# A change to a kernel

A Trainium2 kernel in raw Bass. Each change is traced through the code before it is run; then its result is given, and at the end why.

## The inputs

From the reference program:

~~~python
D_MODEL = 2048
BATCH = 1
SEQ = 256
DEPTH = 1
N_BRANCH = 4
BRANCH_WIDTH = D_MODEL // 4
LRU_WIDTH = BRANCH_WIDTH
LRU_BLOCKS = 8
LRU_BLOCK_DIM = LRU_WIDTH // LRU_BLOCKS
LRU_CONV = 4
LRU_C = 8.0
POOL_WIDTH = BRANCH_WIDTH
POOL_WINDOWS = (2, 4, 8, 16)
POOL_GROUPS = 4
POOL_GROUP_DIM = POOL_WIDTH // POOL_GROUPS
SCONV_WIDTH = BRANCH_WIDTH
SCONV_K = 3
ATTN_HEADS = 8
HEAD_DIM = BRANCH_WIDTH // ATTN_HEADS
ATTN_WIDTH = ATTN_HEADS * HEAD_DIM
Q_BLOCK = 128
D_FF = 4 * D_MODEL
EPS = 1e-6
IN_SIZES = (LRU_WIDTH, POOL_WIDTH, 3 * SCONV_WIDTH, 3 * ATTN_WIDTH, ATTN_HEADS, N_BRANCH * D_MODEL)
N_IN = sum(IN_SIZES)
MIX_WIDTH = D_MODEL // 2
N_BRANCHES = 3
CHUNK = 128
GM_WIDTH = MIX_WIDTH
GM_GROUP_CH = 128
GM_GROUPS = GM_WIDTH // GM_GROUP_CH
S5_WIDTH = MIX_WIDTH
S5_GROUP_CH = 16
S5_GROUPS = S5_WIDTH // S5_GROUP_CH
S5_STATE = 64
DT_MIN = 1e-3
DT_MAX = 1e-1
SB_WIDTH = MIX_WIDTH
SB_HEAD_DIM = 128
SB_HEADS = SB_WIDTH // SB_HEAD_DIM
SB_BLOCK = 128
def setup_inputs(seed=0):
    out = dict(first_inputs(seed))
    for name, value in second_inputs(seed + 1).items():
        if name != "x":
            out[name + "_2"] = value
    return out
def setup_inputs(seed=0):
    import zlib
    import numpy as np
    out = dict(_drawn_inputs(seed))
    spreads = {}
    factors = {'lru_br': 32.478,
     'lru_bi': 22.932,
     'q_norm_g': 4.41,
     'k_norm_g': 4.533,
     'norm1_g_2': 2.731,
     'b_gate_2': 4.159,
     'gm_norm_g_2': 8.0,
     'gm_b_s_2': 3.024,
     's5_lambda_re_2': 64.0,
     's5_lambda_im_2': 64.0,
     's5_log_dt_2': 64.0,
     's5_b_re_2': 64.0,
     's5_b_im_2': 64.0,
     's5_c_re_2': 64.0,
     's5_c_im_2': 64.0,
     's5_b_glu_2': 64.0,
     'norm2_g_2': 5.715}
    for name, (base, spread) in spreads.items():
        noise = np.random.default_rng([zlib.crc32(name.encode()), seed]).standard_normal(out[name].shape)
        drawn = base * np.exp(spread * noise) if base else spread * noise
        out[name] = __import__('jax').numpy.asarray(drawn.astype(out[name].dtype))
    for name, factor in factors.items():
        out[name] = (out[name] * factor).astype(out[name].dtype)
    return out
~~~

## The kernel

This version passes the check below. Parts that the changes do not touch are left out, as marked.

~~~python
import concourse.bass as bass
from concourse import mybir
from contextlib import ExitStack
F32 = mybir.dt.float32
F32R = mybir.dt.float32r
ACT = mybir.ActivationFunctionType
ALU = mybir.AluOpType
AX = mybir.AxisListType.X
P = 128
T = 256
NT = T // P
D = 2048
KD = D // P
CH = 512
UK = 2
NCH = D // CH
FF = 8192
NF = FF // CH
RING = 4
EPS = 1e-6
SL = 1024
NEG = -1.0e30
MODE = "both"
class Steps:
    def __init__(self, gen):
        self.gen = gen
        self.at = next(gen, None)
    def upto(self, p):
        while self.at is not None and self.at <= p:
            self.at = next(self.gen, None)
def build(nc, A, out):
    with ExitStack() as ctx:
# ... lines 33 to 35 left out
        def S(name):
            if name not in sems:
                sems[name] = ctx.enter_context(nc.semaphore(name))
            return sems[name]
# ... lines 40 to 45 left out
        with nc.sbuf_tensor("Z", [P, 2 * NY * T], F32) as Z:
# ... lines 47 to 50 left out
        G = sb("G", [P, 4 * SL])
        NA = 14
        W = sb("W", [P, NA * SL])
# ... lines 54 to 62 left out
        wf = sb("wf", [P, KD, 8])
        wfh = sb("wfh", [P, KD, 8], F32R)
        wfl = sb("wfl", [P, KD, 8], F32R)
        banks = ctx.enter_context(nc.psum_tensor("banks", [P, 8, CH], F32))
        PA = [[banks[:, 2 * b + t, :] for t in range(NT)] for b in range(2)]
        PU = [banks[:, 4 + t, :] for t in range(NT)]
        PT = [banks[:, 6 + t, :] for t in range(NT)]
# ... lines 70 to 77 left out
        s5_d, b_glu, gm_b, even = vA[:, 48:56], vA[:, 56:64], vA[:, 64:72], vA[:, 96:97]
# ... lines 79 to 83 left out
        odd = vec(1)
        nbr = vec(8)
        def slot(t, i, n=1):
            return t[:, SL * i:SL * (i + n)]
# ... lines 88 to 91 left out
        X = tok(slot(W, 0, 4), D)
        XN = tok(slot(W, 4, 4), D)
        GB = slot(W, 8, 2)
# ... lines 95 to 104 left out
        w_in, w_in2 = rows("w_in"), rows("w_in_2")
# ... lines 106 to 111 left out
        FCOL, GATE1, GATE2 = 4096, 4104, 6144
# ... lines 113 to 129 left out
        blocks = {"both": (1, 2), "first": (1,), "second": (2,)}[MODE]
        u0, ts0, down0, find = {}, {}, {}, {}
# ... lines 132 to 150 left out
        evict = {"act": S("acc_read_by_act"), "dve": S("acc_read_by_dve")}
        raw_in = [S(f"raw_in{i}") for i in range(RING)]
        hi_done, lo_done, used = S("whi_ready"), S("wlo_ready"), S("units_multiplied")
        ts_ready, ts_split = S("transposed"), S("transposes_split")
# ... lines 155 to 182 left out
        CT = [slot(Z, 8 + r).rearrange("p (i c) -> p i c", i=8) for r in range(2)]
        GW = slot(G, 3).rearrange("p (g c) -> p g c", g=8)
        BPAD = [slot(W, 4 + r) for r in range(2)]
        CPAD = [slot(W, 9 + r) for r in range(2)]
        BSRC = slot(Z, 10).rearrange("p (r j h) -> p r j h", r=2, j=32)
        CSRC = slot(Z, 4).rearrange("p (r i q) -> p r i q", r=2, i=8)
        GWSRC = slot(Z, 6).rearrange("p (g s) -> p g s", g=8)
        PLO = slot(Z, 11)[:, 0:256].rearrange("p (r k j) -> p r k j", r=2, k=4)
        PHI = slot(W, 13)[:, 768:1024].rearrange("p (r k j) -> p r k j", r=2, k=4)
        D_S, D_C, D_N = (slot(Z, 5)[:, 288 * i:288 * i + 288] for i in range(3))
# ... lines 193 to 205 stand in the diff
        MT_SRC = [(m, i) for m in (CPAD[0], CPAD[1], BPAD[0], BPAD[1], slot(Z, 6)) for i in range(2)]
        MT_DST = [slot(m, j)[:, CH * i:CH * i + CH] for m, j in ((Z, 8), (Z, 9), (Z, 2), (Z, 3), (G, 3)) for i in range(2)]
# ... lines 208 to 217 left out
        def bias_buf(n, k):
            if n == 0:
                return slot(W, 7, 2)[:, CH * k:CH * k + CH]
            return slot(W, 12)[:, CH * ((3 * n + k) % 2):CH * ((3 * n + k) % 2) + CH]
        def end_of(b, ch):
            return ch.u0 + ch.nu - u0[b, "a"]
# ... lines 224 to 230 stand in the diff
            def load(base, i, view):
                if not (isinstance(base, int) and base + i < RING):
# ... lines 233 to 243 stand in the diff
                    load(0, u0[b, "m"] + i, up[:, UK * i:UK * i + UK, 0:CH])
                with sp_.Fori(0, NF - 1) as j:
# ... lines 246 to 253 left out
            for t in range(NT):
                sp_.wait_ge(S("normed"), NT * 2 * NB + t + 1)
                sp_.dma_start(out[0, P * t:P * t + P, :], XN[:, t, :]).then_inc(S("out_written"), 16)
            sp_.wait_ge(S("out_written"), 16 * NT)
        @block.gpsimd
        def _(pool):
            count = [0]
            def chain(ins):
                count[0] += 1
                ins.then_inc(S("pool_chain"), 1)
                pool.wait_ge(S("pool_chain"), count[0])
            tt = nc.gpsimd.tensor_tensor
            gains = [A["norm_mix_g"][0], A["norm_mlp_g"][0], A["norm1_g_2"][0], A["norm2_g_2"][0]]
# ... lines 267 to 274 stand in the diff
            chain(nc.gpsimd.memset(va[96:128, :].rearrange("p (a b c) -> p a b c", b=2, c=16)[:, :, 0, :], 1.0))
            at = 0
# ... lines 277 to 284 left out
            pool.dma_start(vb[0:32, :], A["s5_lambda_re_2"][0].rearrange("(j g) p -> j (g p)", g=2)).then_inc(S("vectors_in"), 16)
            pool.dma_start(vb[32:64, :], A["s5_lambda_im_2"][0].rearrange("(j g) p -> j (g p)", g=2)).then_inc(S("vectors_in"), 16)
            pool.dma_start(ld[64:96, :], A["s5_log_dt_2"][0].rearrange("(j g) -> j g", g=2)).then_inc(S("vectors_in"), 16)
            for m, v in ((ident, 0.0), (UP, 1.0), (NLOW, -1.0), (CM, 0.0), (SM, 0.0), (S01, 1.0)):
                chain(nc.gpsimd.memset(m[:, :], v))
            for m, op, fill, base, step, cm in (
                    (ident, ALU.not_equal, 1.0, 0, -1, 1), (UP, ALU.is_ge, 0.0, 0, 1, -1),
                    (NLOW, ALU.is_ge, 0.0, 0, -1, 1), (CM, ALU.is_ge, NEG, 0, -1, 1),
                    (SM, ALU.is_gt, NEG, 0, 1, -1), (S01, ALU.is_gt, 0.0, 0, 1, -1)):
                chain(nc.gpsimd.affine_select(out=m[:, :], in_=m[:, :], compare_op=op, fill=fill, base=base,
# ... lines 295 to 301 stand in the diff
                bd = BD
                chain(nc.gpsimd.memset(slot(G, 0), 0.0))
                for w, name in enumerate(("lru_wr", "lru_wi")):
                    for half in range(2):
                        pool.dma_start(bd[64 * half:64 * half + 64, w, :, 64 * half:64 * half + 64],
                                       A[name][0].rearrange("(f a) i j -> a i f j", a=2)[half]).then_inc(S("small1_in"), 16)
                pool.dma_start(slot(G, 1)[:, 0:512].rearrange("p (g j) -> p g j", g=4),
                               A["pool_w"][0].rearrange("g i j -> i g j")).then_inc(S("small1_in"), 16)
# ... lines 310 to 315 left out
            def block2():
                pool.wait_ge(S("vA_ready"), 1)
                pool.wait_ge(used, u0[2, "a"])
                bsrc = BSRC
                for r, name in enumerate(("s5_b_re_2", "s5_b_im_2")):
                    pool.dma_start(bsrc[:, r], A[name][0].rearrange("(j g) p h -> (g p) j h", g=2)).then_inc(S("small2_in"), 16)
                csrc = CSRC
                for r, name in enumerate(("s5_c_re_2", "s5_c_im_2")):
                    pool.dma_start(csrc[:, r], A[name][0].rearrange("(i g) h q -> (g h) i q", i=8)).then_inc(S("small2_in"), 16)
                gw = GWSRC
                pool.dma_start(gw, A["gm_w_s_2"][0].rearrange("g t s -> t g s")).then_inc(S("small2_in"), 16)
# ... lines 327 to 389 stand in the diff
            def load_biases(lo, hi):
                for i in range(lo, hi):
                    if i >= 5:
                        g = find[(2, "gate", (i - 2) // 3, (i - 2) % 3)]
                        pool.wait_ge(evict["dve"], g.evicted)
                    load_bias(i // 3, i % 3)
            added = 0
            for bi_, b in enumerate(blocks):
# ... lines 398 to 402 left out
                pool.dma_start(X, XS[bi_ if NB > 1 else 0].rearrange("(t p) n -> p t n", p=P)).then_inc(S("x_in"), 16)
                for n in range(NCH):
                    order = [0, 1, 2, 3] if b == 1 else [2, 0, 1]
                    m = M[:, :, CH * n:CH * n + CH]
                    for k in order[1:]:
                        added += 1
                        pool.wait_ge(evict["dve"], find[(b, "prod", n, k)].evicted)
                        tt(m, m, TMP[added % 2], ALU.add).then_inc(S("tmp_added"), 1)
                        pool.wait_ge(S("tmp_added"), added)
                    if b == 2 and n + 1 < NCH:
                        load_biases(3 * n + 5, min(3 * n + 8, 12))
                pool.wait_ge(ts_split, ts0[b] + 16)
                load_gain(2 * bi_ + 1)
# ... lines 416 to 421 stand in the diff
        @block.scalar
        def _(act):
            st = {"hi": 0, "ts": 0, "norm": 0, "n": 0}
            def chain(ins):
                st["n"] += 1
                ins.then_inc(S("act_chain"), 1)
                act.wait_ge(S("act_chain"), st["n"])
# ... lines 429 to 439 left out
            def norm_scale(need):
                m = st["norm"]
                st["norm"] += 1
                act.wait_ge(*need)
                for t in range(NT):
                    a(XN[:, t, :], X[:, t, :], ACT.Square, accum_out=ss[:, t:t + 1]).then_inc(S("squares"), 1)
                act.wait_ge(S("mean_square"), m + 1)
                a(rs, rs, ACT.Sqrt).then_inc(S("root"), 1)
            def staged(ch, dst, f=ACT.Copy, **kw):
                act.wait_ge(used, ch.u0 + ch.nu)
                for t in range(NT):
                    ins = a(dst[:, t, :], PA[ch.n % 2][t], f, **kw)
                ins.then_inc(evict["act"], 1)
# ... lines 453 to 498 left out
            def copies(b):
                for n, (tag, t, q) in enumerate(TP[b]):
# ... lines 501 to 504 left out
                    scale = 128.0 ** -0.5 if tag[0] == "q" and b == 2 else 1.0
                    a(TDST[b][tag][:, :, P * t:P * t + P], TBANK[b].rearrange("p (f t) -> p f t", t=P),
# ... lines 507 to 513 stand in the diff
                chain(a(LE, LZ, ACT.Abs))
                a(LE, LE, ACT.Exp, scale=-1.0).then_inc(S("z_exp"), 1)
# ... lines 516 to 533 left out
            def pool_sconv():
                for h in range(2):
                    yield PMQ[h] + 2
                    act.wait_ge(S("pool_mm"), h + 1)
                    for g in range(2):
                        ins = a(P_P[:, 2 * h + g, :], PU[1][:, T * g:T * g + T], scale=pscale[:, 2 * h + g:2 * h + g + 1])
                    ins.then_inc(S("pool_scaled"), 1)
                act.wait_ge(S("pool_scaled"), 2)
                a(YH[:, 4:8, :], P_P).then_inc(S("y_hi11"), 1)
                yield 83
                act.wait_ge(S("sconv_ready"), 1)
                a(YH[:, 8:12, :], S_Y).then_inc(S("y_hi12"), 1)
            def attn1():
# ... lines 547 to 551 left out
                for h in range(8):
# ... lines 553 to 562 left out
                    if h >= 2:
                        act.wait_ge(S("attn_mm"), h - 1)
                    a(PTB[h % 2], PT[0][:, 0:3 * P]).then_inc(S("pT_ready"), 1)
                    if h % 2:
                        yield q0 + 8
# ... lines 568 to 585 stand in the diff
                    a(MT_DST[n], PT[1]).then_inc(S("s5_mT_copied"), 1)
                yield S5Q + 74
                act.wait_ge(S("s5_y"), 8)
                a(GS, GS, ACT.Gelu_apprx_tanh).then_inc(S("s5_g"), 1)
                act.wait_ge(S("s5_g"), 1)
                a(YH[:, 8:16, :], GS).then_inc(S("s5_g_hi"), 1)
            def attn2():
                for h in range(8):
                    q0 = HQ2 + 6 * h
                    yield q0 + 2
                    act.wait_ge(S("z_mm"), h + 1)
                    if h:
                        act.wait_ge(S("tri_mm"), h)
                    chain(a(A_E, PT[0][:, 0:384], ACT.Abs))
                    chain(a(A_E, A_E, ACT.Exp, scale=-1.0))
                    a(A_E, A_E, ACT.Ln, bias=1.0).then_inc(S("ln_ready"), 1)
                    yield q0 + 5
                    act.wait_ge(S("tri_mm"), h + 1)
                    if h:
                        act.wait_ge(S("sb_mm"), h)
                    a(A_W, PT[0][:, 0:384], ACT.Exp).then_inc(S("sb_w"), 1)
                    yield q0 + 8
                    act.wait_ge(S("sb_mm"), h + 1)
                    a(YH[:, 16 + h, :], PT[1][:, T:2 * T]).then_inc(S("y_hi22"), 1)
            def gmlp():
                yield GQ - 5
                act.wait_ge(S("s5_bu_read"), 32)
                act.wait_ge(evict["act"], find[(2, "gv", 1)].evicted)
                for t in range(NT):
                    a(banks[:, 4:6, :], GV[:, t, :].rearrange("p (a c) -> p a c", a=2), ACT.Square,
                      accum_out=ss[:, t:t + 1]).then_inc(S("gm_squares"), 1)
                    act.wait_ge(S("gm_squares"), t + 1)
                yield GQ - 2
                act.wait_ge(S("gm_ms"), 1)
                a(rs, rs, ACT.Sqrt).then_inc(S("gm_root"), 1)
                for n in range(4):
                    yield GQ + 10 + 2 * n
                    act.wait_ge(S("gm_T"), n + 1)
                    if n == 0:
                        act.wait_ge(S("sb_mm"), 8)
                    a(YH[:, 2 * n:2 * n + 2, :], PU[n % 2].rearrange("p (k t) -> p k t", t=T)).then_inc(S("y_hi20"), 1)
            def glu_out():
                for i in range(4):
                    yield n_a[2] + GLUQ[i] + 2
                    act.wait_ge(S("glu_T"), i + 1)
                    for kk in range(2):
                        f = 2 * i + kk
                        ins = a(SG[:, f, :], PT[i % 2][:, T * kk:T * kk + T], ACT.Sigmoid, bias=b_glu[:, f:f + 1])
                    ins.then_inc(S("glu_sig"), 1)
                yield n_a[2] + 17
                act.wait_ge(S("glu_y"), 1)
# ... lines 637 to 643 stand in the diff
                a(dst, PT[q % 2].rearrange("p (k t) -> p k t", t=T)).then_inc(S("ts_hi"), 1)
            def mlp(b):
                H0 = ts0[b] + 24
                def split_pair(j, r):
                    act.wait_ge(ts_ready, j * 2 + (H0 + r + 1))
                    a(YH[:, UK * r:UK * r + UK, :], PT[r].rearrange("p (k t) -> p k t", t=T)).then_inc(S("ts_hi"), 1)
# ... lines 650 to 684 left out
                split_pair(NF - 1, 0)
                split_pair(NF - 1, 1)
# ... lines 687 to 699 stand in the diff
                        g.upto(p_)
                for g in gens:
                    g.upto(10 ** 6)
                hi_upto(u0[b, "m"] + RING)
# ... lines 704 to 709 left out
        def _(dve):
            st = {"lo": 0, "norm": 0, "n": 0, "added": 0}
            tt, ts, stt = nc.vector.tensor_tensor, nc.vector.tensor_scalar, nc.vector.scalar_tensor_tensor
            def chain(ins):
                st["n"] += 1
                ins.then_inc(S("dve_chain"), 1)
                dve.wait_ge(S("dve_chain"), st["n"])
            def lo(base, i):
# ... lines 718 to 724 left out
            def split_lo(q, r, hi_, dst):
                dve.wait_ge(S("ts_hi"), q + 1)
                tt(dst, PT[r].rearrange("p (k t) -> p k t", t=T), hi_.bitcast(F32), ALU.subtract).then_inc(ts_split, 1)
            def norm():
                m = st["norm"]
                st["norm"] += 1
                dve.wait_ge(S("squares"), NT * (m + 1))
# ... lines 732 to 738 stand in the diff
                order = [0, 1, 2, 3] if b == 1 else [2, 0, 1]
                for ch in plan[b, "a"] + plan[b, "b"]:
# ... lines 741 to 743 left out
                    if ch.tag[0] == "gate":
                        yield end_of(b, ch) + 3
                        n, k = ch.tag[1:]
                        dve.wait_ge(used, ch.u0 + ch.nu)
                        dve.wait_ge(S(f"bias_in{k}"), 16 * (n + 1))
                        if n == 0:
                            dve.wait_ge(S("s5_state_ready"), 32)
                        for t in range(NT):
                            ins = tt(GT[k][:, t, :], acc[t], bias_buf(n, k), ALU.add)
                    elif ch.tag[0] == "prod":
                        yield end_of(b, ch) + 2
                        n, k = ch.tag[1:]
                        dve.wait_ge(used, ch.u0 + ch.nu)
                        if b == 1 and n > 0:
                            dve.wait_ge(evict["act"], find[(1, "gate", n, k)].evicted)
# ... lines 759 to 768 left out
                            ins = tt(dst[:, t, :], acc[t], GT[k][:, t, :], ALU.mult)
                    else:
# ... lines 771 to 784 stand in the diff
                tt(YL[:, kt:kt + n, :], src, YH[:, kt:kt + n, :].bitcast(F32), ALU.subtract).then_inc(yready(b, k), 1)
            def lru():
                yield 6
# ... lines 788 to 793 stand in the diff
                   fb.unsqueeze(1).to_broadcast([P, 2, 8]), ALU.add)
                ts(nbr, vA[:, 20:28], -1.0, None, ALU.mult)
# ... lines 796 to 807 left out
                ts(LS[:, 16:20], LS[:, 16:20], 8.0, None, ALU.mult).then_inc(S("log_f"), 1)
# ... lines 809 to 867 left out
            def sconv():
                yield 66
                dve.wait_ge(S("stage_copied"), 12)
                chain(tt(S_C, S_C, S_Y, ALU.mult))
                for f in range(4):
                    yield 67 + f
                    x, y = S_C[:, f, :], S_Y[:, f, :]
                    chain(ts(y, x, sconv_w[:, 8 + f:9 + f], None, ALU.mult))
                    for k in (1, 0):
                        s = 2 - k
                        chain(stt(y[:, s:T], x[:, 0:T - s], sconv_w[:, 4 * k + f:4 * k + f + 1], y[:, s:T], ALU.mult, ALU.add))
                yield 75
                dve.wait_ge(S("stage_copied"), 14)
                tt(S_Y, S_Y, S_B, ALU.mult).then_inc(S("sconv_ready"), 1)
                yield 85
                y_lo(1, 2, 8, 4, S_Y, 1)
            def attn1():
                for i, (m, f) in enumerate(((Q1, 1.0 / 8), (K1, 1.0))):
                    yield 12 + 8 * i
                    c = plan[1, "a"][i]
                    dve.wait_ge(evict["act"], c.evicted)
# ... lines 889 to 892 left out
                    ts(s16, s16, 1.0 / 64, EPS, ALU.mult, ALU.add).then_inc(S("qk_ms"), 1)
# ... lines 894 to 899 left out
                    tt(flat, flat, qg[:, i, :].unsqueeze(1).to_broadcast([P, 16, 64]), ALU.mult).then_inc(S("qk_normed"), 1)
                for h in range(8):
# ... lines 902 to 908 left out
                    ts(mx, mx, -1.0, None, ALU.mult).then_inc(S("row_max"), 1)
# ... lines 910 to 913 left out
                    ts(p_[:, 0:P], p_[:, 0:P], rsm[:, 0:1], None, ALU.mult)
                    ts(p_[:, P:3 * P], p_[:, P:3 * P], rsm[:, 1:2], None, ALU.mult).then_inc(S("p_ready"), 1)
                    if h % 2:
# ... lines 917 to 933 stand in the diff
                for k in range(8):
                    ts(D_S[:, 32 * k + 32:32 * k + 64], D_C[:, 32:64], float(1 << k), None, ALU.mult)
                chain(ts(D_S[:, 0:32], D_C[:, 32:64], 0.5, None, ALU.mult))
                magic = 1.5 * 2.0 ** 23
                chain(ts(D_N, D_S, 0.15915494309189535, magic, ALU.mult, ALU.add))
                chain(ts(D_N, D_N, magic, None, ALU.subtract))
# ... lines 940 to 949 stand in the diff
                    ins = nc.vector.tensor_copy(PHI[:, r], m[:, 160:288].rearrange("p (k j) -> p k j", k=4))
                ins.then_inc(S("powers_ready"), 1)
# ... lines 952 to 962 left out
                for dst, p, q, op in ((D_KR, D_R, D_I, ALU.add), (D_KI, D_I, D_R, ALU.subtract)):
                    tt(D_U, p, lam_re, ALU.mult)
# ... lines 965 to 970 stand in the diff
                b3 = BTMP.rearrange("p (j h) -> p j h", j=32)
                acc3 = slot(W, 6)[:, 0:512].rearrange("p (j h) -> p j h", j=32)
# ... lines 973 to 984 left out
                for j in range(32):
                    if j >= 7 and j % 4 == 3:
# ... lines 987 to 998 stand in the diff
                    tt(D1[:, 0], D1[:, 0], D2[:, 1], ALU.add)
                    chain(tt(D1[:, 1], D1[:, 1], D2[:, 0], ALU.subtract))
                    if j >= 2:
                        dve.wait_ge(S("s5_state_ready"), j - 1)
                    m = mag[:, j:j + 1].to_broadcast([P, T])
                    nc.vector.tensor_tensor_scan(ROT[j % 2][:, 0], m, D1[:, 0], 0.0, ALU.mult, ALU.add)
                    nc.vector.tensor_tensor_scan(ROT[j % 2][:, 1], m, D1[:, 1], 0.0, ALU.mult, ALU.add).then_inc(S("s5_r_ready"), 1)
                    dve.wait_ge(S("s5_r_ready"), j + 1)
                yield S5Q + 72
                skip(7)
            def skip(i):
                dve.wait_ge(S("s5_read"), 4 * i + 4)
                stt(GS[:, i, :], XI[:, i, :], s5_d[:, i:i + 1], PT[1][:, 0:T], ALU.mult, ALU.add).then_inc(S("s5_y"), 1)
            def attn2():
                for h in range(8):
                    q0 = HQ2 + 6 * h
                    yield q0 + 2
                    dve.wait_ge(S("ln_ready"), h + 1)
                    chain(stt(A_E, PT[0][:, 0:384], 0.0, A_E, ALU.max, ALU.add))
                    tt(A_E[:, 0:P], A_E[:, 0:P], S01[:, :], ALU.mult)
                    tt(A_E[:, 2 * P:3 * P], A_E[:, 2 * P:3 * P], S01[:, :], ALU.mult).then_inc(S("sp_ready"), 1)
                    yield q0 + 8
                    y_lo(2, 2, 16 + h, 1, PT[1][:, T:2 * T].unsqueeze(1), h + 1)
            def gmlp():
                yield S5Q + 75
                dve.wait_ge(S("s5_g_hi"), 1)
                tt(YL[:, 8:16, :], GS, YH[:, 8:16, :].bitcast(F32), ALU.subtract).then_inc(S("s5_g_split"), 1)
                yield GQ - 3
                dve.wait_ge(S("gm_squares"), 2)
                ts(rs, ss, 1.0 / 1024, EPS, ALU.mult, ALU.add).then_inc(S("gm_ms"), 1)
# ... lines 1029 to 1047 left out
            def glu_out():
                yield n_a[2] + 16
                dve.wait_ge(S("glu_sig"), 4)
                tt(GS, GS, SG, ALU.mult).then_inc(S("glu_y"), 1)
                yield n_a[2] + 18
                y_lo(2, 1, 8, 8, GS, 1)
# ... lines 1054 to 1116 left out
            ts(odd, even, -1.0, 1.0, ALU.mult, ALU.add).then_inc(S("vA_ready"), 1)
            dve.wait_ge(S("vA_ready"), 1)
            for b in blocks:
                lo_upto(u0[b, "a"] + RING)
                norm()
                for i in range(8):
                    split_lo(ts0[b] + i, i % 2, XH[:, UK * i:UK * i + UK, :], XL[:, UK * i:UK * i + UK, :])
                gens = [Steps(g) for g in ([evictions(b)] + (
                    [attn1(), lru(), pool(), sconv()] if b == 1 else [s5(), attn2(), gmlp(), glu_out()]) + [merge_lo(b)])]
                for p_ in range(u0[b, "m"] - u0[b, "a"]):
                    lo_upto(u0[b, "a"] + p_ + 1)
                    for g in gens:
                        g.upto(p_)
                lo_upto(u0[b, "m"] + RING - 1)
                for g in gens:
                    g.upto(10 ** 6)
# ... lines 1133 to 1139 left out
        def _(pe):
            st = {"norm": 0, "sb": 0, "s5_out": 0}
            def mm(out_, l, r, start=True, stop=True, **kw):
                return nc.tensor.matmul(out_, l, r, start=start, stop=stop, **kw)
# ... lines 1144 to 1166 left out
            def stage_transposes(b):
                stages = 0
                for n, (tag, t, q) in enumerate(TP[b]):
# ... lines 1170 to 1173 left out
                    else:
                        src = ST[stages // 2 % 2]
                        pe.wait_ge(evict["act"], find[(b, tag, 0) if b == 1 else (b,) + tag].evicted)
# ... lines 1177 to 1188 left out
            def lru():
# ... lines 1190 to 1199 left out
                pe.wait_ge(S("masks_ready"), 1)
                mm(PU[1][0:8, 0:T], LS[:, 0:8], UP[:, :])
                mm(PU[1][0:8, P:T], LS[:, 8:16], UP[:, 0:P], start=False, skip_group_check=True).then_inc(S("cum_mm"), 1)
# ... lines 1203 to 1209 stand in the diff
                    ins.then_inc(S("lru_mm"), 1)
                for h in range(2):
                    yield PMQ[h]
# ... lines 1213 to 1235 left out
            def attn1():
# ... lines 1237 to 1262 left out
            def s5():
                for n in range(10):
                    yield BQ[n]
                    src, i = MT_SRC[n]
                    if n:
                        pe.wait_ge(S("s5_mT_copied"), n)
                    pe.wait_ge(S("c_pad"), 1)
                    if n >= 4:
                        pe.wait_ge(S("b_pad"), 1)
                    if n >= 8:
                        pe.wait_ge(S("gm_w_tril"), 1)
                    for f in range(4):
                        ins = tr(PT[1][:, P * f:P * f + P], src[:, CH * i + P * f:CH * i + P * f + P])
                    ins.then_inc(S("s5_mT"), 1)
# ... lines 1277 to 1289 left out
            def s5_out():
                for j in range(32):
                    yield S5Q + 2 * j + 7
                    i, c = j // 4, 32 * (j % 4)
                    pe.wait_ge(S("s5_state_ready"), j + 1)
                    if j == 0:
                        pe.wait_ge(S("s5_mT_copied"), 10)
                    if j % 4 == 0 and i:
                        pe.wait_ge(S("s5_y"), i)
# ... lines 1299 to 1305 stand in the diff
            def attn2():
                z = PT[0]
                for h in range(8):
# ... lines 1309 to 1325 left out
                    mm(z[:, T:3 * P], ident[:, :], SM[:, :], **kw).then_inc(S("tri_mm"), 1)
                    yield q0 + 6
                    pe.wait_ge(S("sb_w"), h + 1)
                    pe.wait_ge(evict["act"], find[(2, "v", h // 4)].evicted)
# ... lines 1330 to 1338 left out
            def gmlp():
# ... lines 1340 to 1358 left out
            def glu_out():
                for i in range(4):
                    yield n_a[2] + GLUQ[i]
                    pe.wait_ge(evict["act"], find[(2, "glu", i // 2)].evicted)
                    if i >= 2:
                        pe.wait_ge(S("glu_sig"), i - 1)
                    else:
                        pe.wait_ge(yready(2, 2), 8)
                    for k in range(UK):
                        for t in range(NT):
                            ins = tr(PT[i % 2][:, T * k + P * t:T * k + P * t + P],
                                     ST[i // 2][:, t, P * (2 * (i % 2) + k):P * (2 * (i % 2) + k) + P])
# ... lines 1371 to 1376 stand in the diff
                        pe.wait_ge(S("glu_sig"), 4)
# ... lines 1378 to 1383 stand in the diff
                H1, H2 = YH, YL
                def split(j, r):
                    pe.wait_ge(ts_split, j * 2 + (H0 + r - 1))
                    pair(None, r, HB[1], 2 * P * r)
                def down(j, base, i0):
                    pe.wait_ge(ts_split, j * 2 + (H0 + 2))
                    for i in range(8):
                        n = i // 2
                        if i % 2 == 0:
                            pe.wait_ge(evict["dve"], j * 4 + (e0 + n - 1))
# ... lines 1394 to 1409 left out
                pe.wait_ge(S(f"hidden{b}_ready"), NF)
# ... lines 1411 to 1419 left out
            for b in blocks:
# ... lines 1421 to 1426 left out
                for ch in plan[b, "a"] + plan[b, "b"]:
                    if ch.n >= 2 and chunks[ch.n - 2] is not None:
                        pe.wait_ge(evict[chunks[ch.n - 2].by], chunks[ch.n - 2].evicted)
# ... lines 1430 to 1446 left out
def kernel(**inputs):
# ... lines 1448 to 1452 left out
    arrays, aps = {}, {}
    for name in _INS:
# ... lines 1455 to 1460 stand in the diff
    r = _run(nc, [arrays], core_ids=[0])
    return r.results[0]["out_0"]
~~~

## The check

Each version is built for the chip and then run in the instruction-level simulator with its race detector on. The run must end, and the outputs must be finite and agree with the reference within bounds. A version can fail by a data race, a semaphore race, a deadlock, NaN or inf, wrong values, a read of memory that it has not written, or a refusal by the build. The simulator fills memory that was never written with NaN and refuses most reads of bytes that still belong to an earlier tile. The race detector takes semaphore waits and drains, with what follows from them, as order. Queue order serves between TensorE's matmuls and transposes, except in the row-tile case below; on another engine it does not order a compute instruction's write after an earlier compute instruction's read, whatever the distance. It also counts as data races, when nothing orders them, two engines on one PSUM bank and 32-partition quadrant, reads included; two matmuls from different row tiles of one tiling mode into one bank and quadrant; and two Pool instructions in which different Q7 cores both read or both write the same 16 partitions, the cores being counted from each operand's start partition. A wait on an engine's compute instruction covers its earlier compute instructions. Most reads of SBUF or PSUM bytes last written under another tensor's name are refused, padding included.

## Change 1, to the kernel above

~~~diff
--- before.py
+++ after.py
@@ -193,13 +193,16 @@
         D_DT, D_X, D_TH, D_R, D_I = (slot(Z, 5)[:, 864 + 32 * i:896 + 32 * i] for i in range(5))
         D_KR, D_KI, D_D, D_U, D_V = (slot(Z, 11)[:, 256 + 32 * i:288 + 32 * i] for i in range(5))
         BTMP = slot(Z, 11)[:, 512:1024]
-        TAB = [slot(G, i).rearrange("p (r j l) -> p r j l", r=2, j=2) for i in range(2)]
-        W16 = slot(G, 2).rearrange("p (r j l) -> p r j l", r=2, j=32)
+        NTAB, TG = 5, 8
+        TAB = [G[:, 512 * i:512 * i + 512].rearrange("p (r t) -> p r t", r=2) for i in range(NTAB)]
+        TNEW = [slot(G, 2 * r, 2).rearrange("p (j t) -> p j t", t=T) for r in range(2)]
         ROT = [slot(W, 7)[:, 512 * i:512 * i + 512].rearrange("p (r t) -> p r t", r=2) for i in range(2)]
         D1, D2 = (slot(W, 6)[:, 512 * i:512 * i + 512].rearrange("p (r t) -> p r t", r=2) for i in range(2))
-        ST1, ST2 = slot(W, 8)[:, 0:512], slot(W, 8)[:, 512:1024]
-        STATE = ST1.rearrange("p (r t) -> p r t", r=2)
+        STATE = [m.rearrange("p (r t) -> p r t", r=2) for m in (slot(W, 8)[:, 0:512], slot(G, 2)[:, 512:1024])]
+        STMP = slot(W, 8)[:, 512:1024].rearrange("p (r t) -> p r t", r=2)
+        PARQ = 104
         S5Q, HQ2, GQ = 26, 57, 104
+        S5_TILES = 32
         GLUQ = [8, 9, 12, 13]
         n_a = {b: u0[b, "b"] - u0[b, "a"] for b in blocks}
         BQ = [6 + 2 * n for n in range(10)]
@@ -224,7 +227,7 @@
         def merge_positions(b):
             p3 = find[(b, "prod", NCH - 1, 0 if b == 1 else 2)].u0 - u0[b, "a"]
             po = find[(b, "out", 0)].u0 - u0[b, "a"]
-            return [p3 + 1 + i for i in range(6)] + [po - 1] * 2
+            return [p3 + 1 + i for i in range(6)] + [po + 3] * 2
         block = ctx.enter_context(nc.Block())
         @block.sync
         def _(sp_):
@@ -233,11 +236,22 @@
                     sp_.wait_ge(lo_done, base + (i - RING + 1))
                 sp_.dma_start(raw[:, i % RING, :].rearrange("p (k n) -> p k n", n=CH), view)\
                    .then_inc(raw_in[i % RING], 16)
+            def tables():
+                for j in range(S5_TILES):
+                    yield S5Q + 2 * j + 1 if j >= NTAB else 6 + j
+                    if j == 0:
+                        sp_.wait_ge(S("tables_saved"), 32 * S5_TILES // TG)
+                    if j >= NTAB:
+                        sp_.wait_ge(S("s5_state_ready"), j - NTAB + 1)
+                    sp_.dma_start(TAB[j % NTAB], A["tables"][j]).then_inc(S(f"table_in{j % NTAB}"), 16)
+            sp_.dma_start(X, A["x"][0].rearrange("(t p) n -> p t n", p=P)).then_inc(S("first_x_in"), 16)
             for b in blocks:
+                branch = Steps(tables() if b == 2 else iter(()))
                 for ph in "ab":
                     for ch in plan[b, ph]:
                         for i in range(ch.nu):
                             load(0, ch.u0 + i, ch.w[:, UK * i:UK * i + UK, ch.col:ch.col + CH])
+                            branch.upto(ch.u0 + i - u0[b, "a"])
                 up = rows("w_mlp_up" if b == 1 else "w_mlp_in_2")
                 dn = rows("w_mlp_down" if b == 1 else "w_mlp_out_2")
                 for i in range(8):
@@ -267,8 +281,6 @@
             gains = ({1: gains[:2], 2: gains[2:]}[blocks[0]] if NB == 1 else gains) + [A["final_g_2"]]
             def load_gain(m):
                 pool.dma_start(GB, gains[m].partition_broadcast(P)).then_inc(S("gain_in"), 16)
-            pool.dma_start(X, A["x"][0].rearrange("(t p) n -> p t n", p=P)).then_inc(S("x_in"), 16)
-            load_gain(0)
             va, vb = slot(Z, 0)[:, 0:P], slot(Z, 0)[:, P:2 * P]
             ld = slot(Z, 0)[:, 2 * P:2 * P + 2]
             chain(nc.gpsimd.memset(va, 0.0))
@@ -295,7 +307,6 @@
                                               pattern=[[step, m.shape[1]]], channel_multiplier=cm))
             nc.gpsimd.memset(NONE[:, :], -1.0).then_inc(S("masks_ready"), 1)
             def block1():
-                pool.dma_start(wf[:, :, :], w_in[:, :, FCOL:FCOL + 8]).then_inc(S("small1_in"), 16)
                 for i, name in enumerate(("q_norm_g", "k_norm_g")):
                     pool.dma_start(qg[:, i, :], A[name][0].partition_broadcast(P)).then_inc(S("small1_in"), 16)
                 pool.dma_start(fb, A["forget_b"][0].partition_broadcast(P)).then_inc(S("small1_in"), 16)
@@ -327,63 +338,46 @@
                 pool.wait_ge(S("small2_in"), 16 * 5)
                 nc.gpsimd.affine_select(out=gw, in_=gw, compare_op=ALU.is_ge, fill=0.0, base=0,
                                         pattern=[[0, 8], [-1, P]], channel_multiplier=1).then_inc(S("gm_w_tril"), 1)
-                pw, plo, w16 = PHI, PLO, W16
-                pool.wait_ge(S("powers_ready"), 1)
-                pa, pb = ST1, ST2
-                def double(c, s, lo, nj, pc, ps, ta, tb, done=None):
-                    ta = ta[:, 0:nj * lo].rearrange("p (j l) -> p j l", j=nj)
-                    tb = tb[:, 0:nj * lo].rearrange("p (j l) -> p j l", j=nj)
-                    pc = pc.unsqueeze(2).to_broadcast([P, nj, lo])
-                    ps = ps.unsqueeze(2).to_broadcast([P, nj, lo])
-                    c0, s0 = c[:, :, 0:lo], s[:, :, 0:lo]
-                    tt(ta, c0, pc, ALU.mult)
-                    chain(tt(tb, s0, ps, ALU.mult))
-                    chain(tt(c[:, :, lo:2 * lo], ta, tb, ALU.subtract))
-                    tt(ta, c0, ps, ALU.mult)
-                    chain(tt(tb, s0, pc, ALU.mult))
-                    if done is None:
-                        chain(tt(s[:, :, lo:2 * lo], ta, tb, ALU.add))
-                    else:
-                        tt(s[:, :, lo:2 * lo], ta, tb, ALU.add).then_inc(S(done[0]), 1)
-                        pool.wait_ge(S(done[0]), done[1])
-                nc.gpsimd.memset(w16[:, 0, :, 0:1], 1.0)
-                chain(nc.gpsimd.memset(w16[:, 1, :, 0:1], 0.0))
-                for k in range(4):
-                    double(w16[:, 0], w16[:, 1], 1 << k, 32, plo[:, 0, k], plo[:, 1, k], pa, pb)
-                tabs, rr = TAB, ROT
-                ps_, pq = (v.rearrange("p (r t) -> p r t", r=2) for v in (pa, pb))
-                def tables(h):
-                    tab = tabs[h % 2]
-                    if h >= 2:
-                        pool.wait_ge(S("s5_r_ready"), 2 * h - 2)
-                    for r in range(2):
-                        chain(nc.gpsimd.tensor_copy(tab[:, r, :, 0:16], w16[:, r, 2 * h:2 * h + 2, :]))
-                    for k in range(4, 8):
-                        double(tab[:, 0], tab[:, 1], 1 << k, 2, pw[:, 0, k - 4, 2 * h:2 * h + 2],
-                               pw[:, 1, k - 4, 2 * h:2 * h + 2], pb[:, 0:256], pb[:, 256:512],
-                               ("table_ready", h + 1) if k == 7 else None)
-                def remod(j):
-                    tab, r = tabs[(j // 2) % 2], rr[j % 2]
-                    c = tab[:, 0, j % 2].unsqueeze(1).to_broadcast([P, 2, T])
-                    s = tab[:, 1, j % 2].unsqueeze(1).to_broadcast([P, 2, T])
+                for j in range(S5_TILES):
+                    tab, r, state = TAB[j % NTAB], ROT[j % 2], STATE[j % 2]
+                    c, s = (tab[:, i].unsqueeze(1).to_broadcast([P, 2, T]) for i in range(2))
                     pool.wait_ge(S("s5_r_ready"), j + 1)
-                    if j:
-                        pool.wait_ge(S("s5_read"), j)
-                    tt(ps_, r, c, ALU.mult)
-                    chain(tt(pq, r, s, ALU.mult))
-                    tt(ps_[:, 0], ps_[:, 0], pq[:, 1], ALU.subtract)
-                    tt(ps_[:, 1], ps_[:, 1], pq[:, 0], ALU.add).then_inc(S("s5_state_ready"), 1)
+                    if j >= 2:
+                        pool.wait_ge(S("s5_read"), j - 1)
+                    tt(state, r, c, ALU.mult)
+                    chain(tt(STMP, r, s, ALU.mult))
+                    tt(state[:, 0], state[:, 0], STMP[:, 1], ALU.subtract)
+                    tt(state[:, 1], state[:, 1], STMP[:, 0], ALU.add).then_inc(S("s5_state_ready"), 1)
                     pool.wait_ge(S("s5_state_ready"), j + 1)
-                tables(0)
-                for h in range(16):
-                    if h + 1 < 16:
-                        tables(h + 1)
-                    remod(2 * h)
-                    remod(2 * h + 1)
                 pool.wait_ge(S("s5_read"), 32)
                 pool.dma_start(GMG, A["gm_norm_g_2"][0].partition_broadcast(P)).then_inc(S("gm_gain_in"), 16)
                 for k in range(3):
                     load_bias(0, k)
+            def make_tables():
+                ta, tb = slot(W, 10), slot(W, 11)
+                pool.wait_ge(S("powers_ready"), 1)
+                for g in range(S5_TILES // TG):
+                    c, s = TNEW
+                    if g:
+                        pool.wait_ge(S("tables_saved"), 32 * g)
+                    nc.gpsimd.memset(c[:, :, 0:1], 1.0)
+                    chain(nc.gpsimd.memset(s[:, :, 0:1], 0.0))
+                    for k in range(8):
+                        n, pw = 1 << k, (PLO if k < 4 else PHI)[:, :, k % 4, TG * g:TG * g + TG]
+                        a_ = ta[:, 0:TG * n].rearrange("p (j l) -> p j l", j=TG)
+                        b_ = tb[:, 0:TG * n].rearrange("p (j l) -> p j l", j=TG)
+                        pc, ps = (pw[:, i].unsqueeze(2).to_broadcast([P, TG, n]) for i in range(2))
+                        c0, s0 = c[:, :, 0:n], s[:, :, 0:n]
+                        tt(a_, c0, pc, ALU.mult)
+                        chain(tt(b_, s0, ps, ALU.mult))
+                        chain(tt(c[:, :, n:2 * n], a_, b_, ALU.subtract))
+                        tt(a_, c0, ps, ALU.mult)
+                        chain(tt(b_, s0, pc, ALU.mult))
+                        chain(tt(s[:, :, n:2 * n], a_, b_, ALU.add))
+                    for i, m in enumerate(TNEW):
+                        pool.dma_start(A["tables"][TG * g:TG * g + TG, :, i, :].rearrange("j p t -> p j t"), m)\
+                            .then_inc(S("tables_saved"), 16)
+                pool.wait_ge(S("tables_saved"), 32 * S5_TILES // TG)
             def load_bias(n, k):
                 pool.dma_start(bias_buf(n, k), A["b_gate_2"][0, k, CH * n:CH * n + CH].partition_broadcast(P))\
                     .then_inc(S(f"bias_in{k}"), 16)
@@ -416,6 +410,7 @@
                 pool.wait_ge(S("normed"), NT * (2 * bi_ + 2))
                 load_gain(2 * bi_ + 2)
                 if b != blocks[-1]:
+                    make_tables()
                     pool.wait_ge(evict["dve"], down0[b] + NF * NCH)
                     pool.dma_start(A["x1"].rearrange("(t p) n -> p t n", p=P), X).then_inc(S("x_saved"), 16)
                     pool.wait_ge(S("x_saved"), 16)
@@ -507,7 +502,7 @@
                       scale=scale).then_inc(S("stage_copied"), 1)
             def lru():
                 yield 1
-                act.wait_ge(S("small1_in"), 16 * 9)
+                act.wait_ge(S("wf_in"), 16)
                 a(wfh[:, :, :], wf[:, :, :]).then_inc(S("wf_hi"), 1)
                 yield 9
                 act.wait_ge(S("z_ready"), 1)
@@ -568,18 +563,20 @@
                         act.wait_ge(S("attn_mm"), h + 1)
                         i = h // 2
                         a(YH[:, 12 + i, :], PT[1][:, T * (i % 2):T * (i % 2) + T]).then_inc(S("y_hi13"), 1)
-            def s5a():
-                yield 2
+            def s5_params():
+                yield PARQ
+                act.wait_ge(S("attn_mm"), 8)
                 a(D_DT, log_dt, ACT.Exp).then_inc(S("s5_dt"), 1)
                 act.wait_ge(S("s5_x"), 1)
                 a(D_TH, D_X, ACT.Tanh, scale=0.5)
                 a(mag, D_X, ACT.Exp).then_inc(S("s5_mag"), 1)
-                yield 3
+                yield PARQ + 2
                 act.wait_ge(S("s5_reduced"), 1)
                 a(D_C, D_S, ACT.Abs).then_inc(S("s5_abs"), 1)
                 act.wait_ge(S("s5_cos_arg"), 1)
                 a(D_C, D_C, ACT.Sin)
                 a(D_S, D_S, ACT.Sin).then_inc(S("s5_sin"), 1)
+            def s5a():
                 for n in range(10):
                     yield BQ[n] + 2
                     act.wait_ge(S("s5_mT"), n + 1)
@@ -637,7 +634,7 @@
                 a(YH[:, 8:16, :], GS).then_inc(S("y_hi21"), 1)
             def merge_hi(b):
                 for i, q in enumerate(merge_positions(b)):
-                    yield q + (2 if i < 6 else 3)
+                    yield q + (2 if i < 6 else 1)
                     split_hi(ts0[b] + 8 + i, XH[:, UK * i:UK * i + UK, :])
             def split_hi(q, dst):
                 act.wait_ge(ts_ready, q + 1)
@@ -687,13 +684,15 @@
                 for i in range(4, 8):
                     hi(base, i)
                 st["hi"] = base + 8
+            act.dma_start(GB, A["norm_mix_g"][0].partition_broadcast(P)).then_inc(S("first_gain_in"), 16)
+            act.dma_start(wf[:, :, :], w_in[:, :, FCOL:FCOL + 8]).then_inc(S("wf_in"), 16)
             for bi_, b in enumerate(blocks):
                 hi_upto(u0[b, "a"] + RING)
-                norm_scale((S("x_in"), 16) if bi_ == 0 else (evict["dve"], down0[blocks[0]] + NF * NCH))
+                norm_scale((S("first_x_in"), 16) if bi_ == 0 else (evict["dve"], down0[blocks[0]] + NF * NCH))
                 for i in range(8):
                     split_hi(ts0[b] + i, XH[:, UK * i:UK * i + UK, :])
                 gens = [Steps(g) for g in ([evictions(b), copies(b)] + (
-                    [attn1(), lru(), pool_sconv()] if b == 1 else [s5a(), attn2(), gmlp(), glu_out()]) + [merge_hi(b)])]
+                    [attn1(), lru(), pool_sconv(), s5_params()] if b == 1 else [s5a(), attn2(), gmlp(), glu_out()]) + [merge_hi(b)])]
                 for p_ in range(u0[b, "m"] - u0[b, "a"]):
                     hi_upto(u0[b, "a"] + p_ + 1)
                     for g in gens:
@@ -732,7 +731,7 @@
                 ts(rs, ss, 1.0 / D, EPS, ALU.mult, ALU.add).then_inc(S("mean_square"), 1)
                 dve.wait_ge(S("root"), m + 1)
                 chain(nc.vector.reciprocal(rs, rs))
-                dve.wait_ge(S("gain_in"), 16 * (m + 1))
+                dve.wait_ge(S("gain_in") if m else S("first_gain_in"), 16 * max(m, 1))
                 for t in range(NT):
                     stt(XN[:, t, :], X[:, t, :], rs[:, t:t + 1], GB, ALU.mult, ALU.mult).then_inc(S("normed"), 1)
             def evictions(b):
@@ -771,14 +770,14 @@
                         yield end_of(b, ch) + 3
                         n = ch.tag[1]
                         dve.wait_ge(used, ch.u0 + ch.nu)
-                        dve.wait_ge(S("x_in"), 16 * (blocks.index(b) + 2))
+                        dve.wait_ge(S("x_in"), 16 * (blocks.index(b) + 1))
                         for t in range(NT):
                             x = X[:, t, CH * n:CH * n + CH]
                             ins = tt(x, acc[t], x, ALU.add)
                     ins.then_inc(evict["dve"], 1)
             def merge_lo(b):
                 for i, q in enumerate(merge_positions(b)):
-                    yield q + (2 if i < 6 else 3)
+                    yield q + (2 if i < 6 else 1)
                     split_lo(ts0[b] + 8 + i, i % 2, XH[:, UK * i:UK * i + UK, :], XL[:, UK * i:UK * i + UK, :])
             def y_lo(b, k, kt, n, src, hi_count):
                 dve.wait_ge(S(f"y_hi{b}{k}"), hi_count)
@@ -788,6 +787,7 @@
                 dve.wait_ge(S("wf_hi"), 1)
                 tt(wfl[:, :, :], wf[:, :, :], wfh[:, :, :].bitcast(F32), ALU.subtract).then_inc(S("wf_split"), 1)
                 yield 9
+                dve.wait_ge(S("small1_in"), 16 * 8)
                 dve.wait_ge(S("f_mm"), 1)
                 dve.wait_ge(S("vA_ready"), 1)
                 tt(LZ[:, 0:16].rearrange("p (t h) -> p t h", t=2), PU[1][:, 0:16].rearrange("p (t h) -> p t h", t=2),
@@ -917,17 +917,8 @@
                         yield q0 + 8
                         i = h // 2
                         y_lo(1, 3, 12 + i, 1, PT[1][:, T * (i % 2):T * (i % 2) + T].unsqueeze(1), i + 1)
-            def s5():
-                dve.wait_ge(S("vA_ready"), 1)
-                yield 1
-                dve.wait_ge(S("small2_in"), 16 * 5)
-                for r in range(2):
-                    sgn = 1.0 if r == 0 else -1.0
-                    for q in range(2):
-                        v = CPAD[r].rearrange("p (i q e) -> p i q e", i=8, q=2)[:, :, q, :]
-                        ins = ts(v, CSRC[:, r], (even, odd)[q], sgn, ALU.mult, ALU.mult)
-                ins.then_inc(S("c_pad"), 1)
-                yield 2
+            def s5_params():
+                yield PARQ
                 dve.wait_ge(S("s5_dt"), 1)
                 tt(D_X, lam_re, D_DT, ALU.mult).then_inc(S("s5_x"), 1)
                 chain(tt(D_C[:, 32:64], lam_im, D_DT, ALU.mult))
@@ -940,10 +931,10 @@
                 for c in (6.28125, 1.934051513671875e-3, 1.2556658656e-06):
                     chain(stt(D_S, D_N, -c, D_S, ALU.mult, ALU.add))
                 ts(D_S, D_S, 3.1415925, -3.1415925, ALU.min, ALU.max).then_inc(S("s5_reduced"), 1)
-                yield 3
+                yield PARQ + 2
                 dve.wait_ge(S("s5_abs"), 1)
                 ts(D_C, D_C, -1.0, 1.5707963705062866, ALU.mult, ALU.add).then_inc(S("s5_cos_arg"), 1)
-                yield 4
+                yield PARQ + 4
                 dve.wait_ge(S("s5_sin"), 1)
                 for r, m in enumerate((D_C, D_S)):
                     nc.vector.tensor_copy(PLO[:, r], m[:, 32:160].rearrange("p (k j) -> p k j", k=4))
@@ -965,6 +956,15 @@
                     chain(tt(D_V, q, lam_im, ALU.mult))
                     chain(tt(D_U, D_U, D_V, op))
                     chain(tt(dst, D_U, D_D, ALU.mult))
+            def s5():
+                yield 1
+                dve.wait_ge(S("small2_in"), 16 * 5)
+                for r in range(2):
+                    sgn = 1.0 if r == 0 else -1.0
+                    for q in range(2):
+                        v = CPAD[r].rearrange("p (i q e) -> p i q e", i=8, q=2)[:, :, q, :]
+                        ins = ts(v, CSRC[:, r], (even, odd)[q], sgn, ALU.mult, ALU.mult)
+                ins.then_inc(S("c_pad"), 1)
                 yield 5
                 def mul(dst, kk, r):
                     return tt(dst, BSRC[:, r], kk.unsqueeze(2).to_broadcast([P, 32, 16]), ALU.mult)
@@ -987,12 +987,10 @@
                         yield S5Q + 2 * j + 1
                         skip(j // 4 - 1)
                     yield S5Q + 2 * j + 2
-                    tab = TAB[(j // 2) % 2]
-                    c = tab[:, 0, j % 2].unsqueeze(1).to_broadcast([P, 2, T])
-                    s = tab[:, 1, j % 2].unsqueeze(1).to_broadcast([P, 2, T])
+                    c, s = (TAB[j % NTAB][:, i].unsqueeze(1).to_broadcast([P, 2, T]) for i in range(2))
                     bu = PU[j % 2].rearrange("p (r t) -> p r t", r=2)
                     dve.wait_ge(S("bu_mm"), j + 1)
-                    dve.wait_ge(S("table_ready"), j // 2 + 1)
+                    dve.wait_ge(S(f"table_in{j % NTAB}"), 16 * (j // NTAB + 1))
                     tt(D1, bu, c, ALU.mult)
                     tt(D2, bu, s, ALU.mult).then_inc(S("s5_bu_read"), 1)
                     dve.wait_ge(S("s5_bu_read"), j + 1)
@@ -1203,7 +1201,7 @@
                 for f in range(4):
                     yield LRUQ[f]
                     pe.wait_ge(S("lru_u"), 1)
-                    pe.wait_ge(S("small1_in"), 16 * 9)
+                    pe.wait_ge(S("small1_in"), 16 * 8)
                     pe.wait_ge(S("stage_copied"), sum(q < LRUQ[f] for _, _, q in TP[1]))
                     for w in range(2):
                         ins = mm(PU[1][:, T * w:T * w + T], BD[:, w, f, :], L_U[:, f, :])
@@ -1299,7 +1297,7 @@
                     if st["sb"]:
                         pe.wait_ge(yready(2, 2), st["sb"])
                     for r in range(2):
-                        ins = mm(PT[1][c:c + 32, 0:T], CT[r][:, i, c:c + 32], STATE[:, r, :], start=r == 0, stop=r == 1,
+                        ins = mm(PT[1][c:c + 32, 0:T], CT[r][:, i, c:c + 32], STATE[j % 2][:, r, :], start=r == 0, stop=r == 1,
                                  tile_position=(0, c))
                     ins.then_inc(S("s5_read"), 1)
                     st["s5_out"] = j + 1
@@ -1371,6 +1369,9 @@
                     ins.then_inc(S("glu_T"), 1)
             def merge(b, before):
                 for i, q in enumerate(merge_positions(b)):
+                    if i == 6:
+                        yield q - 4
+                        pe.wait_ge(ts_split, ts0[b] + 14)
                     yield q
                     pe.wait_ge(S("tmp_added"), before + (gates_of(b) - 1) * (i // 2 + 1))
                     if i == 0 and b == 2:
@@ -1378,6 +1379,7 @@
                     g = ts0[b] + 8 + i
                     pe.wait_ge(ts_split, g - 1)
                     pair(g, i % 2, M, 2 * P * i)
+                yield q + 2
                 pe.wait_ge(ts_split, ts0[b] + 16)
             def mlp(b):
                 H0, e0 = ts0[b] + 24, down0[b]
@@ -1455,6 +1457,7 @@
         a = _np.ascontiguousarray(inputs[name])
         arrays[f"in_{name}"] = a
         aps[name] = nc.dram_tensor(f"in_{name}", a.shape, _mybir.dt.from_np(a.dtype), kind="ExternalInput").ap()
+    aps["tables"] = nc.dram_tensor("tables", (32, 128, 2, T), _mybir.dt.float32, kind="Internal").ap()
     aps["x1"] = nc.dram_tensor("x1", (T, D), _mybir.dt.float32, kind="Internal").ap()
     out = nc.dram_tensor("out_0", (1, T, D), _mybir.dt.float32, kind="ExternalOutput").ap()
     build(nc, aps, out)
~~~

### Trace

1. Hunks in order.
 - Layout: TAB becomes five 512-column buffers in G columns 0..2559; TNEW is G slots 0-1 and 2-3; STATE gets two buffers, W slot 8 columns 0..511 and G columns 2560..3071; STMP is W slot 8's upper half; W16, ST1 and ST2 go.
 - merge_positions: the last two move from po-1 to po+3.
 - sync: `tables()` loads `A["tables"][j]` on `table_in{j % 5}`; x loads first on `first_x_in`.
 - Pool: x and gain loads and the wf load are removed; table building moves to `make_tables()` at the end of block 1; remod remains.
 - Act: wf wait, `s5_params` at PARQ=104, merge_hi offsets, two new DMAs.
 - DVE: gain and x counts, `small1_in` wait, s5_params split from s5, table waits.
 - PE: `small1_in` 8, STATE[j%2], merge waits.
 - kernel: DRAM tensor "tables".

2. Counts for renamed semaphores. `x_in` previously had the first load plus one per block, with the wait at 16*(index+2); now one per block, index+1: block 1 waits 16, block 2 waits 32. `gain_in`: norm m=0 waits first_gain_in with 16*max(0,1)=16; m=1 waits gain_in 16, which is load_gain(1), the first remaining load. m=2 waits 32, load_gain(2). The counts agree. `small1_in` goes from 9 to 8 after removal of one load: 2 q/k gains, fb, 4 BD, 1 pool_w make 8 printed; matching the old 9 with wf.

3. Is GB overwritten early? Pool's load_gain(1) comes after `ts_split >= ts0+16`, later than norm 0. The first x read of Act follows first_x_in. DVE's norm reads X after `squares`, which follows Act's wait on first_x_in. Closed by transitivity. The block's x reload into X by Pool stands behind lines 398-402, left out, unchanged by the diff; the XS[0] load overwrites W slots 0-3, written earlier by the sync DMA, whose completion was waited on by Act and inherited there through the norm chain.

4. wf: Act's wf load waits on `wf_in` before wfh; DVE reads wf after `wf_hi`, so ordered. fb is read by DVE after `small1_in >= 128`, newly placed at yield 9. For qg, DVE's attn1 reads it at yield 13 after position 9, and generators run in list order by position; attn1 at 13 comes after lru at 9. Closed: at p=9 lru runs before p=13. PE's BD wait is retained at 8.

5. s5_params on DVE. Is the generator in the block 1 list? The Act gens for b==1 become `[attn1(), lru(), pool_sconv(), s5_params()]`. The DVE gens line, printed unchanged outside any hunk, is `[attn1(), lru(), pool(), sconv()] if b == 1 else [s5(), attn2(), gmlp(), glu_out()]`. DVE's `s5_params` is thus defined at `def s5_params():` but the question is whether anything calls it. The printed DVE loop does not. The DVE evictions body or left-out lines 1054 to 1116 might. Here a generator is driven through `Steps`.

6. Left-out DVE regions that could call it include 809-867 (lru/pool), parts of 889-913 (attn1), 1029-1047 (gmlp) and 1054-1116. Those lines are unchanged from the earlier version, and before the change no DVE function named s5_params existed, since the diff creates `def s5_params():` in DVE by replacing `def s5():`. An unchanged line calling it would have raised a NameError in the passing version unless it were unreached. So no call exists in left-out lines, and the only candidates are added lines. The added lines are all shown, and none in the DVE block calls it. The body is therefore never run.

7. The consequence on Act. Its s5_params is driven: `yield PARQ`, then `act.wait_ge(S("attn_mm"), 8)`, then `a(D_DT, log_dt, ACT.Exp).then_inc(S("s5_dt"), 1)`, then `act.wait_ge(S("s5_x"), 1)`. The increment of s5_x is DVE's `tt(D_X, lam_re, D_DT, ALU.mult).then_inc(S("s5_x"), 1)`, inside the uncalled DVE generator. s5_x stays at 0. Even if block 1 has fewer than 104 positions, `g.upto(10 ** 6)` drains the generator, so Act emits the wait.

8. Does anything else increment s5_x? Printed lines hold one increment, and it lies in the uncalled body. Act is in order, so it stops in block 1: later hi splits, merge hi parts and block 1's MLP hi copies never issue. Sync stops on lo_done, PE on the lo count. Pool's make_tables waits `powers_ready`, 1, incremented in the same uncalled body.

9. Could Python read the DVE `for b in blocks` line differently? The line `gens = [Steps(g) for g in ([evictions(b)] + (` with the following `[attn1(), lru(), pool(), sconv()] if b == 1` is printed as in the before state; it stands between hunks "@@ -987" and "@@ -1203", neither of which touches it. The printed kernel is the version before, so the after version keeps it.

10. Remaining places, briefly. TNEW occupies G 0..4095, and in make_tables block 1's use of G is past; STATE[1] at G 2560..3071 overlaps TNEW only before tables_saved. GW in G slot 3 is 3072..4095, clear of STATE[1]. Table loads: j=5 waits s5_state_ready 1, by which Pool's remod 0 is finished, and DVE's D1/D2 reads precede s5_r_ready. Two STATE buffers: j=2 waits s5_read 1, so PE has finished reading buffer 0. The table semaphores have at most one load in flight each. Merge: the PE wait for ts_split ts0+14 at q-4 = po-1 is met by splits at p3+8. These close.

11. Could a race or a NaN read be met sooner? Before the stall, new accesses are the first x, gain and wf loads, ordered in steps 3 and 4. D_DT's destination in Z slot 5 is read after attn_mm 8; its overlap with block 1 data there depends on left-out lines 88-104 and 155-182. The stall holds on every schedule, whatever that overlap. The forecast is that Act waits for ever on s5_x, and Pool on powers_ready, so the run cannot end.

Verdict before the run: it deadlocks (chance of passing: 4 in 100).

### Result

The version deadlocked.

~~~text
DeadlockException: Deadlock detected!
simulate(): machine quiescent with 45 timeline(s) still parked — deadlock:
  core 0 I-1615: parked on SemWait { wait: SyncWait { sync_type: semaphore, id: 101, ant_name: Some("acc_read_by_dve"), wait_mode: sem_ge_imm, wait_value: Some(4), wait_reg: None }, receive_overhead_ns: 35 }
  core 0 I-268: parked on SemWait { wait: SyncWait { sync_type: semaphore, id: 107, ant_name: Some("wlo_ready"), wait_mode: sem_ge_imm, wait_value: Some(106), wait_reg: None }, receive_overhead_ns: 0 }
  core 0 I-2833: parked on SemWait { wait: SyncWait { sync_type: semaphore, id: 188, ant_name: Some("s5_x"), wait_mode: sem_ge_imm, wait_value: Some(1), wait_reg: None }, receive_overhead_ns: 8 }
  core 0 I-5519: parked on SemWait { wait: SyncWait { sync_type: semaphore, id: 106, ant_name: Some("whi_ready"), wait_mode: sem_ge_imm, wait_value: Some(106), wait_reg: None }, receive_overhead_ns: 7 }
  core 0 I-9419: parked on SemWait { wait: SyncWait { sync_type: semaphore, id: 107, ant_name: Some("wlo_ready"), wait_mode: sem_ge_imm, wait_value: Some(106), wait_reg: None }, receive_overhead_ns: 29 }
[cut]
~~~

## Trying a fix

Steps 5 to 8 found this fault: the parked wait on `s5_x` for 1 is Act's, and the Vector list for block 1 never starts `s5_params()`. A repair must drive that body in block 1, since `make_tables()` needs `powers_ready` before block 2.

~~~diff
--- before.py
+++ after.py
@@ -1121,5 +1121,5 @@
                     split_lo(ts0[b] + i, i % 2, XH[:, UK * i:UK * i + UK, :], XL[:, UK * i:UK * i + UK, :])
                 gens = [Steps(g) for g in ([evictions(b)] + (
-                    [attn1(), lru(), pool(), sconv()] if b == 1 else [s5(), attn2(), gmlp(), glu_out()]) + [merge_lo(b)])]
+                    [attn1(), lru(), pool(), sconv(), s5_params()] if b == 1 else [s5(), attn2(), gmlp(), glu_out()]) + [merge_lo(b)])]
                 for p_ in range(u0[b, "m"] - u0[b, "a"]):
                     lo_upto(u0[b, "a"] + p_ + 1)
~~~

The two `s5_params` generators then meet at `PARQ` and `PARQ + 2`, each wait answered at the same or an earlier position, and `powers_ready` frees `make_tables()`. The message shows `attn_mm` at 8 already passed. What stays open is whether Z slots 5 and 11 and the end of W slot 13 are free that early in block 1, and the table path that the deadlock hid. The printed orders there hold, so a pass is likely. Chance of passing: 82 in 100.

The patched version passed the check.

The pass confirms that the uncalled Vector generator was the only fault the check meets; the patched version was not run on a chip. The patch cures it: it starts work the change already contained, adds no wait beyond those written in that body, and gives up nothing of the change. The pass also answers, for the simulator, what the try left open: the table path, and whether Z slots 5 and 11 and the end of W slot 13 are free, which rested on left-out lines.

## Why change 1 failed

The deciding rule comes from the code: a wait whose increment is never emitted cannot end. Before the change this work stood inside `s5()`, which Vector's block 2 list called. The Trainium skill, page "Debugging Trainium Hangs", lists unsatisfiable semaphore waits as a cause of hangs, so a chip would hang too; not run there.

The trace in hindsight. The forecast of a deadlock with Act on `s5_x` was right, and steps 5 to 8 decided it. Step 6 covered left-out lines by inference: an unchanged call to a name created here would have failed earlier.

Step 11 is false in "Pool on powers_ready": `make_tables()` stands after Pool's add loop and `ts_split` wait, and the message likely has Pool at `acc_read_by_dve` 4, inside that loop. Its remark that D_DT's destination "is read after attn_mm 8" is also false: `a(D_DT, log_dt, ACT.Exp)` writes it there. Step 10's "block 1's use of G is past" rested partly on left-out lines; the patched version's pass settles that in the simulator.

To carry over. When work split between engines by semaphores is moved into a new generator, check that every engine's generator list calls its part, since an uncalled part can leave another engine's wait without an increment.
